# A change to a kernel

A Trainium2 kernel in Tile. Each change is traced through the code before it is run; then its result is given, and at the end why.

## The inputs

From the reference program:

~~~python
D_MODEL = 2048
BATCH = 1
SEQ = 256
DEPTH = 1
MLA_HEADS = 8
QK_NOPE = 128
QK_ROPE = 64
V_HEAD = 128
Q_LORA = 512
KV_LORA = 512
ROPE_THETA = 10000.0
Q_BLOCK = 128
GDN_HEADS = 8
GDN_DK = 128
GDN_DV = 128
CONV_WIDTH = 4
CHUNK = 64
GDN_QK = GDN_HEADS * GDN_DK
GDN_V = GDN_HEADS * GDN_DV
CONV_CH = 2 * GDN_QK + GDN_V
D_FF = ((8 * D_MODEL // 3 + 255) // 256) * 256
EPS = 1e-6
IN_SIZES = (Q_LORA, KV_LORA, QK_ROPE, GDN_QK, GDN_QK, GDN_V, GDN_V, GDN_HEADS, GDN_HEADS, 2 * D_MODEL)
IN_WIDTH = Q_LORA + KV_LORA + QK_ROPE + 2 * GDN_QK + 2 * GDN_V + 2 * GDN_HEADS + 2 * D_MODEL
N_MIXERS = 3
EXPAND = 2
D_INNER = EXPAND * D_MODEL
CHUNK_2 = 128
A_GROUPS = 8
A_GROUP_DIM = D_INNER // A_GROUPS
B_GROUPS = 8
B_GROUP_DIM = D_INNER // B_GROUPS
POOL_WINDOWS = (2, 4, 8, 16)
C_GROUPS = len(POOL_WINDOWS)
C_GROUP_DIM = D_INNER // C_GROUPS
_drawn_inputs = setup_inputs
def setup_inputs(seed=0):
    out = dict(first_inputs(seed))
    for name, value in second_inputs(seed + 1).items():
        if name != "x":
            out[name + "_2"] = value
    return out
def setup_inputs(seed=0):
    import zlib
    import numpy as np
    out = dict(_drawn_inputs(seed))
    spreads = {}
    factors = {'b_ada': 5.264,
     'norm_mix': 8.0,
     'norm_ffn': 8.0,
     'q_a_norm': 8.0,
     'kv_a_norm': 8.0,
     'gdn_norm': 8.0,
     'a_v_gain_2': 6.228}
    for name, (base, spread) in spreads.items():
        noise = np.random.default_rng([zlib.crc32(name.encode()), seed]).standard_normal(out[name].shape)
        drawn = base * np.exp(spread * noise) if base else spread * noise
        out[name] = jnp.asarray(drawn.astype(out[name].dtype))
    for name, factor in factors.items():
        out[name] = (out[name] * factor).astype(out[name].dtype)
    return out
~~~

## The kernel

This version passes the check below. Parts that the changes do not touch are left out, as marked.

~~~python
import math
from collections import deque
from contextlib import ExitStack
import numpy as np
import concourse.bass as bass
import concourse.tile as tile
from concourse import mybir
from concourse._compat import with_exitstack
F32 = mybir.dt.float32
F32R = mybir.dt.float32r
I32 = mybir.dt.int32
AF = mybir.ActivationFunctionType
ALU = mybir.AluOpType
AX = mybir.AxisListType
PSUM = bass.MemoryType.PSUM
P = 128
T = 256
NT = T // P
D = 2048
KD = D // P
DFF = 5632
DIN = 4096
H = 8
EPS = 1e-6
NB = 512
NW = 64
NW2 = 4
BACKLOG = 2.5
APART = 8 * (16 * P + 16)
C_C, C_NMIX, C_NFFN, C_QN, C_KVN, C_CONV, C_BS, C_BADA = 0, 16, 32, 48, 52, 56, 152, 160
N_COLS = 224
K_ID, K_ONES, K_SEL, K_U = 0, 128, 256, 258
K_STRICT, K_AMASK, K_LEV = K_U + 128, K_U + 256, K_U + 640
K_ROPE = K_LEV + 256
N_CONST = K_ROPE + 128
# ... lines 36 to 57 left out
def two_pi_parts():
    rest, parts = 2.0 * math.pi, []
    for _ in range(3):
        e = math.floor(math.log2(rest)) - 11
        part = math.floor(rest / 2.0 ** e) * 2.0 ** e
        parts.append(part)
        rest -= part
    return parts
class Pace:
    def __init__(self):
        self.t = {"PE": 0.0, "ACT": 0.0, "DVE": 0.0, "POOL": 0.0, "SP": 0.0, "DMA": 0.0, "DGE": 0.0}
        self.written, self.read, self.alias = {}, {}, {}
        self.end = 0.0
    def key(self, ap):
        n = ap.tensor.name
        return self.alias.get(n, n)
    def dma(self, queue, nbytes, reads, writes):
        start = self.start("DMA", self.t[queue], reads, writes)
        self.t[queue] = start + 0.05
        self.t["DGE"] = max(self.t["DGE"], start) + 0.48
        self.t["DMA"] = max(self.t["DMA"], self.t["DGE"] + 0.65)
        self.op("DMA", max(nbytes / 360e3, 0.06), reads, writes, 0.4)
    def op(self, eng, cost, reads, writes, after=0.0):
        end = self.start(eng, self.t[eng], reads, writes) + cost
        self.t[eng] = end
        end += after
        for a in reads:
            self.read.setdefault(self.key(a), {})[eng] = end
        for a in writes:
            self.written[self.key(a)] = end, eng
            self.read[self.key(a)] = {}
        self.end = max(self.end, end)
        return end
    def start(self, eng, start, reads, writes):
        w = [self.key(a) for a in writes]
        for k in [self.key(a) for a in reads] + w:
            end, by = self.written.get(k, (0.0, eng))
            if by != eng or eng in ("DVE", "ACT"):
                start = max(start, end)
        for k in w:
            for by, end in self.read.get(k, {}).items():
                if by != eng:
                    start = max(start, end)
        return start
class Paced:
    def __init__(self, engine, name, pace):
        self.engine, self.name, self.pace = engine, name, pace
    def __getattr__(self, what):
        fn = getattr(self.engine, what)
# ... lines 107 to 143 left out
def block_kernel(ctx, tc, A):
    nc = tc.nc
    pace = Pace()
# ... lines 147 to 149 left out
    cp = ctx.enter_context(tc.tile_pool(name="cp", bufs=1))
    sp = ctx.enter_context(tc.tile_pool(name="sp", bufs=1))
    wk = ctx.enter_context(tc.tile_pool(name="wk", bufs=1))
    first_phase = ExitStack()
    p1 = first_phase.enter_context(tc.tile_pool(name="p1", bufs=1))
    ps_g = ctx.enter_context(tc.tile_pool(name="ps_g", bufs=4, space=PSUM))
    ps_m = ctx.enter_context(tc.tile_pool(name="ps_m", bufs=4, space=PSUM))
    dr = ctx.enter_context(tc.tile_pool(name="dr", bufs=1, space=bass.MemoryType.DRAM))
    count = [0]
    second = []
    def name(s):
        count[0] += 1
        return f"{s}_{count[0]}"
    def wt(shape=(P, NB), dt=F32, s="w"):
        return wk.tile(list(shape), dt, tag="w", bufs=NW, name=name(s))
    def wt2(shape=(P, NB), dt=F32, s="w"):
        return second[0].tile(list(shape), dt, tag="w2", bufs=NW2, name=name(s))
    def small(n, s="s"):
        return cp.tile([P, n], F32, tag=f"small{n}", bufs=3 if n >= 64 else 10, name=name(s))
    def keep(shape, s, dt=F32):
        return cp.tile(list(shape), dt, tag=s, bufs=1, name=s)
    def bc(ap, n):
        return ap.unsqueeze(len(ap.shape)).broadcast_to(list(ap.shape) + [n])
    def mid(ap, n):
        return ap.unsqueeze(1).broadcast_to([ap.shape[0], n, ap.shape[1]])
    now = [0.0]
    banks_free = [0.0] * 4
    def mbank(shape=(P, NB)):
        assert banks_free
        banks_free.remove(min(banks_free))
        return ps_m.tile(list(shape), F32, tag="m", name=name("m"))
    def full(n=1):
        return sum(b <= now[0] for b in banks_free) < n
    def done(n=1):
        for _ in range(n):
            banks_free.append(pace.end)
    cols = keep([P, N_COLS], "cols")
    sync.dma_start(out=cols, in_=A["cols"])
    con = keep([P, N_CONST], "con")
# ... lines 189 to 193 left out
    zero = keep([P, NB], "zero")
# ... lines 195 to 200 left out
    def rsqrt(m, n, s="rs", iters=3):
        t = cp.tile([P, n], I32, tag=f"rsi{n}", bufs=3, name=name("rsi"))
        y = small(n, s)
        a = small(n, "rsa")
        dve.tensor_scalar(out=t, in0=m.bitcast(I32), scalar1=1, scalar2=None, op0=ALU.logical_shift_right)
        dve.tensor_scalar(out=y.bitcast(I32), in0=t, scalar1=-1, scalar2=0x5F3759DF, op0=ALU.mult, op1=ALU.add)
        for _ in range(iters):
            dve.scalar_tensor_tensor(out=a, in0=y, scalar=-0.5, in1=y, op0=ALU.mult, op1=ALU.mult)
            dve.tensor_tensor(out=a, in0=a, in1=m, op=ALU.mult)
            dve.scalar_tensor_tensor(out=y, in0=a, scalar=1.5, in1=y, op0=ALU.add, op1=ALU.mult)
        return y
    def tanh_half(x, out):
        act.activation(out=out, in_=x, func=AF.Tanh, scale=0.5)
    def copy(out, x):
        act.activation(out=out, in_=x, func=AF.Copy)
    def split(src, s, alloc=None):
        alloc = alloc or wt
        h, l = alloc((P, 4, P), F32R, s + "h"), alloc((P, 4, P), F32R, s + "l")
        copy(h, src)
        dve.tensor_tensor(out=l, in0=src, in1=h.bitcast(F32), op=ALU.subtract)
        return h, l
    def tpose4(nat, n=4):
        b = mbank((P, 4, P))
        for k in range(n):
            pe.transpose(b[:, k, :], nat[:, k * P:(k + 1) * P] if len(nat.shape) == 2 else nat[:, k, :], ident)
        return b
    stream = deque()
    loaded = deque()
    ready = deque()
    RAW, AHEAD = 6, 4
    rings = {}
    def ring(x, s, n):
        rings[s] = rings.get(s, -1) + 1
        pace.alias[x.tensor.name] = f"{s}{rings[s] % n}"
    def load():
        while stream and len(loaded) + sum(r[0] == "side" for r in ready) < RAW:
            src, shape, fn, on_pe = stream.popleft()
            raw = None
            if src is not None:
                raw = sp.tile([P] + shape, F32, tag="raw", bufs=RAW, name=name("raw"))
                ring(raw, "raw", RAW)
                sync.dma_start(out=raw, in_=src)
            loaded.append((raw, fn, on_pe))
    def process():
        load()
        while loaded:
            raw, fn, on_pe = loaded.popleft()
            if on_pe:
                ready.append(("side", raw, fn))
                continue
            if fn is not None:
                pace.end = 0.0
                fn(raw)
                load()
                continue
            h = sp.tile(list(raw.shape), F32R, tag="wh", bufs=AHEAD, name=name("wh"))
            l = sp.tile(list(raw.shape), F32R, tag="wl", bufs=AHEAD, name=name("wl"))
            ring(h, "wh", AHEAD)
            ring(l, "wl", AHEAD)
            copy(h, raw)
            dve.tensor_tensor(out=l, in0=raw, in1=h.bitcast(F32), op=ALU.subtract)
            ready.append((h, l))
            load()
            return
    def sides():
        while ready and ready[0][0] == "side":
            _, raw, fn = ready.popleft()
            pace.end = 0.0
            fn(raw)
            load()
    late = []
    active = []
    ready_at = {}
    def spawn(g, first=False):
        ready_at[id(g)] = pace.end
        active.insert(0 if first else len(active), g)
    def spawn_first(g):
        spawn(g, True)
    def chains(force=False):
        if force:
            events = list(ready_at.values()) + banks_free + [pace.t["DVE"] - BACKLOG]
            events = [e for e in events if e > now[0]]
            now[0] = max(pace.t["PE"], min(events) if events else now[0])
        else:
            now[0] = pace.t["PE"]
        ran = True
        while ran:
            ran = False
            for g in list(active):
                if ready_at.get(id(g), 0.0) > now[0] or pace.t["DVE"] > now[0] + BACKLOG:
                    continue
                pace.end = 0.0
                r = next(g, "done")
                if r == "done":
                    active.remove(g)
                    del ready_at[id(g)]
                elif r != "wait":
                    ready_at[id(g)] = pace.end
                    ran = True
    def tick(mm):
        sides()
        while sum(r[0] != "side" for r in ready) < AHEAD and (stream or loaded):
            n = len(stream) + len(loaded)
            process()
            if n == len(stream) + len(loaded):
                break
        sides()
        now_, late[:] = late[:], []
        h, l = ready.popleft()
        mm(h, l, 0)
        for f in now_:
            pace.end = 0.0
            f()
        chains()
        mm(h, l, 1)
        chains()
    def idle():
        now_, late[:] = late[:], []
        for f in now_:
            pace.end = 0.0
            f()
        chains(True)
    def until(cond):
        n = 0
        while not cond():
            idle()
            n += 1
            assert n < 4000
    def settle():
        until(lambda: not late and not active)
    def gemm(units, stat, then, width=NB, halves=None):
        banks = [ps_g.tile([P, width], F32, tag="g", name=name("g")) for _ in range(NT)]
        for b in banks:
            ring(b, "g", 4)
        halves = halves or range(2 * units)
        for n in halves:
            u, i = n // 2, n % 2 * 2
            until(lambda: stat[u] is not None and None not in stat[u] and (stat is not hT or n < hready[0]))
            def mm(h, l, k):
                for t in range(NT):
                    xh, xl = stat[u][t]
                    first, last = n == halves[0] and k == 0, n == halves[-1] and k == 1
                    pe.matmul(banks[t], xh[:, i + k, :], h[:, k, :], start=first, stop=False)
                    pe.matmul(banks[t], xh[:, i + k, :], l[:, k, :], start=False, stop=False)
                    pe.matmul(banks[t], xl[:, i + k, :], h[:, k, :], start=False, stop=last)
            tick(mm)
        late.append(lambda: then(banks))
    def to_stat(dst, t, nat, s, alloc=None):
        while full():
            yield "wait"
        b = tpose4(nat)
        yield 0.0
        dst[t] = split(b, s, alloc)
        done()
        yield 0.6
    w_m = A["w_in_m"]
    NFIRST = 12
    def weights(src, halves=None):
        return [(src[n // 2, n % 2], [2, src.shape[4]], None, False) for n in halves or range(2 * src.shape[0])]
    def first_weights(b, halves):
        return weights(A["w_in_s"] if b == "s" else w_m[b], halves)
    acc = {}
    def matvec(n, src, step, end):
        st = {}
        def begin(_):
            while not banks_free:
                chains(True)
            st["b"] = mbank((P, n))
            pe.matmul(st["b"], ident, zero[:, 0:n], start=True, stop=False)
        def product(i):
            def fn(raw):
                for g in range(4):
                    k, at = step(i, g)
                    pe.matmul(st["b"][32 * g:32 * g + 1, at:at + NB // 2], cact[:, k:k + 1], raw[:, g, :],
                              start=False, stop=i == len(src) - 1)
            return fn
        def go():
            yield 0.0
            r = wt((P, n), s="rows")
            copy(r, st["b"])
            done()
            yield 0.0
            yield from end(r)
        return ([(None, None, begin, True)] + [(s, [4, NB // 2], product(i), True) for i, s in enumerate(src)]
                + [(None, None, lambda _: spawn_first(go()), True)])
    def ada_first(part):
        if part < 2:
            return matvec(NB // 2, [A["w_ada0"][part, k].rearrange("p a b n -> p (a b) n") for k in range(KD // 2)],
                          lambda i, g: (2 * i + g // 2, 0), lambda r: first_h(part, r))
        return matvec(NB // 2, [A["w_ada1"][part - 2, k].rearrange("p a (b n) -> p (a b) n", b=2) for k in range(KD)],
                      lambda i, g: (i, 0), lambda r: first_h(part, r))
    def ada(chunk, after):
        src = A["w_ada"][chunk - 2]
        return matvec(NB, [src[j, k].rearrange("p (a b) -> p a b", a=4) for j in range(2) for k in range(KD)],
                      lambda i, g: (i % KD, i // KD * (NB // 2)), lambda r: after(chunk, r))
    def ada_late(chunk):
        acc = []
        def begin(_):
            for j in range(4):
                acc.append(wt(s="acc"))
                pool.memset(acc[j], 0.0)
                sync.dma_start(out=acc[j][0:1], in_=A["b_ada"][chunk:chunk + 1, j * NB:(j + 1) * NB])
        def step(j, k):
            def fn(raw):
                for i in range(2):
                    dve.scalar_tensor_tensor(out=acc[2 * j + i], in0=raw[:, i, :], scalar=cact[:, k:k + 1],
                                             in1=acc[2 * j + i], op0=ALU.mult, op1=ALU.add)
            return fn
        def go():
            out = []
            for j in range(4):
                while full():
                    yield "wait"
                b = mbank()
                pe.matmul(b, ones, acc[j], start=True, stop=True)
                yield 0.0
                r = wt(s="modrow")
                copy(r, b)
                done()
                out.append(r)
                yield 0.0
            rows[chunk] = out
        return ([(None, None, begin, False)]
                + [(A["w_ada"][chunk - 2, j, k].rearrange("p (a b) -> p a b", a=2), [2, NB], step(j, k), False)
                   for j in range(2) for k in range(KD)]
                + [(None, None, lambda _: spawn_first(go()), False)])
    rows = {}
    def mod_rows(chunk, r):
        sel = wt((P, 4, P), s="sel")
        dve.tensor_copy(sel, bc(ident[:, ::32], P))
        bias = [wt(s="bias") for _ in range(4)]
        for j in range(4):
            sync.dma_start(out=bias[j], in_=A["b_ada"][chunk:chunk + 1, j * NB:(j + 1) * NB].broadcast_to([P, NB]))
        yield 0.0
        for j in range(4):
            while full():
                yield "wait"
            b = mbank((P, 2, NB // 2))
            for i in range(2):
                pe.matmul(b[:, i, :], sel[:, 2 * (j % 2) + i, :], r[:, j // 2 * (NB // 2):(j // 2 + 1) * (NB // 2)],
                          start=True, stop=True)
            yield 0.0
            dve.tensor_tensor(out=bias[j], in0=b.rearrange("p a b -> p (a b)"), in1=bias[j], op=ALU.add)
            done()
            yield 0.0
            act.activation(out=bias[j], in_=bias[j], func=AF.Copy, scale=0.5)
        rows[chunk] = bias
    def mod_cols(chunk, r):
        while full():
            yield "wait"
# ... lines 451 to 454 left out
        yield 0.0
        o = keep([P, KD], f"mod{chunk}")
        at = C_BADA + (chunk - 1) * KD
        dve.tensor_tensor(out=o, in0=b.rearrange("p a b c -> p (a b c)"), in1=cols[:, at:at + KD], op=ALU.add)
        done()
        yield 0.1
        rows[chunk] = o
    def merge(main, side, upto):
        out, n = [], 0
        for i, e in enumerate(main):
            out.append(e)
            m = min(len(side), -(-(i + 1) * len(side) // upto))
            out += side[n:m]
            n = m
        return out + side[n:]
    first_blocks = ["s"] + list(range(NFIRST))
    FIRST_ORDER = ["s", 0, 1, 2, 3, 4, ("q", 0), 5, ("q", 1), 6, ("kv", 0), 7, ("kv", 2), 8, 9, 10, 11]
    SECOND_ORDER = [12, 13, ("q", 2), ("kv", 1), ("kv", 3), 14, 15, 16, 17]
    SLICES = [[0], [1], [2, 3], [4, 5], [6, 7]]
    start = ada_first(0)
    stream.extend(start)
    main = [[e for b in first_blocks for e in first_weights(b, s)] for s in SLICES[:4]]
    stream.extend(merge(main[0], ada_first(1), len(main[0]) - 4))
    for s in range(1, 4):
        stream.extend(merge(main[s], ada_first(s + 1), len(main[s]) - 4))
    m = []
    for b in FIRST_ORDER:
        m += weights(A["w_u" + b[0]][b[1]]) if isinstance(b, tuple) else first_weights(b, SLICES[4])
    for b in SECOND_ORDER:
        m += weights(A["w_u" + b[0]][b[1]] if isinstance(b, tuple) else w_m[b])
    for w in ("w_o_mla", "w_o_gdn"):
        m += [e for j in range(4) for e in weights(A[w][j])]
    stream.extend(merge(m, ada(3, mod_cols) + ada(4, mod_cols) + ada(2, mod_rows), len(m) - 4))
    stream.extend([e for j in range(4) for e in weights(A["w_o"][j])])
    stream.extend(merge([e for j in range(2 * DFF // NB) for e in weights(A["w_gate_up"][j])], ada_late(5), 160))
    stream.extend([e for j in range(4) for e in weights(A["w_down"][j])])
    stream.extend([e for j in range(24) for e in weights(A["a_w_in"][j])])
    stream.extend([e for j in range(4) for e in weights(A["a_w_out"][j])])
    cact = keep([P, KD], "cact")
    tanh_half(cols[:, C_C:C_C + KD], cact)
    dve.tensor_scalar(out=cact, in0=cact, scalar1=0.5, scalar2=0.5, op0=ALU.mult, op1=ALU.add)
    dve.tensor_tensor(out=cact, in0=cact, in1=cols[:, C_C:C_C + KD], op=ALU.mult)
    ssb = [mbank((P, 4, P)) for _ in range(NT)]
    for t in range(NT):
        tot = wt((P, 4, P), s="sq")
        act.activation(out=tot, in_=xT[0][t], func=AF.Square)
        for u in range(1, 4):
            sq = wt((P, 4, P), s="sq")
            act.activation(out=sq, in_=xT[u][t], func=AF.Square)
            dve.tensor_tensor(out=tot, in0=tot, in1=sq, op=ALU.add)
        pe.matmul(ssb[t].rearrange("p a b -> p (a b)"), ones, tot.rearrange("p a b -> p (a b)"), start=True, stop=True)
    ms = wt((P, NT, P), s="ms")
    for t in range(NT):
        dve.tensor_reduce(out=ms[:, t, :], in_=ssb[t].rearrange("p k t -> p t k"), axis=AX.X, op=ALU.add)
    done(NT)
    dve.tensor_scalar(out=ms, in0=ms, scalar1=1.0 / D, scalar2=EPS, op0=ALU.mult, op1=ALU.add)
    rsb = wt((P, NT, P), s="rsb")
    tmp = wt((P, NT, P), s="tmp")
# ... lines 513 to 517 left out
    def scale_x(u):
        for t in range(NT):
            dve.tensor_tensor(out=xT[u][t], in0=xT[u][t], in1=mid(rsb[:, t, :], 4), op=ALU.mult)
    hT = [None] * 4
    hready = [0]
    def first_h(part, r):
        n = 2 if part < 2 else 4
        u = max(part - 1, 0)
        k0 = 2 if part == 1 else 0
        at = 4 * u + k0
        while full():
# ... lines 529 to 560 left out
            yield 0.0
        for t in range(NT):
            dve.tensor_tensor(out=hT[u][t][1][:, s], in0=xT[u][t][:, s], in1=hT[u][t][0][:, s].bitcast(F32),
                              op=ALU.subtract)
        hready[0] = 2 * u + 2 if part else 1
        yield 0.0
    load()
    for _ in start:
        raw, fn, _ = loaded.popleft()
        fn(raw)
        load()
    scale_x(0)
    until(lambda: hready[0])
    act.dma_start(out=con[:, K_U:], in_=A["const"][:, K_U:])
    pos = keep([P, NT], "pos", I32)
    act.dma_start(out=pos, in_=A["positions"])
    gnorm = keep([P, P], "gnorm")
    act.dma_start(out=gnorm, in_=A["gdn_norm"].broadcast_to([P, P]))
    headv = keep([P, 16], "headv")
    act.dma_start(out=headv, in_=A["headv"].broadcast_to([P, 16]))
    rope = keep([P, NT, 64], "rope")
    parts = two_pi_parts()
    def rope_tables():
        posf = small(NT, "posf")
        dve.tensor_copy(posf, pos)
        for t in range(NT):
            ang = small(64, "ang")
            q = small(64, "q")
            qh = small(64, "qh")
            r = rope[:, t, :]
            big = 1.5 * 2.0 ** 23
            dve.tensor_scalar(out=ang, in0=con[:, K_ROPE:K_ROPE + 64], scalar1=posf[:, t:t + 1], scalar2=None,
                              op0=ALU.mult)
            dve.scalar_tensor_tensor(out=q, in0=ang, scalar=1.0 / (2.0 * math.pi),
                                     in1=con[:, K_ROPE + 64:K_ROPE + 128], op0=ALU.mult, op1=ALU.add)
            dve.tensor_scalar(out=q, in0=q, scalar1=big, scalar2=None, op0=ALU.add)
            dve.tensor_scalar(out=q, in0=q, scalar1=big, scalar2=None, op0=ALU.subtract)
            dve.tensor_scalar(out=qh, in0=q, scalar1=big * 4096.0, scalar2=None, op0=ALU.add)
            dve.tensor_scalar(out=qh, in0=qh, scalar1=big * 4096.0, scalar2=None, op0=ALU.subtract)
            dve.tensor_tensor(out=q, in0=q, in1=qh, op=ALU.subtract)
            yield 1.0
            x = ang
            for part in parts:
                for m in (qh, q):
                    dve.scalar_tensor_tensor(out=r, in0=m, scalar=-part, in1=x, op0=ALU.mult, op1=ALU.add)
                    x = r
            dve.scalar_tensor_tensor(out=r, in0=con[:, K_ROPE + 64:K_ROPE + 128], scalar=2.0 * math.pi, in1=r,
                                     op0=ALU.mult, op1=ALU.add)
            dve.tensor_scalar(out=r, in0=r, scalar1=math.pi, scalar2=-math.pi, op0=ALU.min, op1=ALU.max)
            yield 1.0
        act.activation(out=rope, in_=rope, func=AF.Sin)
        yield 0.0
    def rotate(out, x, t, heads):
        sin = mid(rope[:, t, 0:32], heads)
        cos = mid(rope[:, t, 32:64], heads)
        x1, x2 = x[:, :, 0:32], x[:, :, 32:64]
        for o, a, b, op in ((out[:, :, 0:32], x1, x2, ALU.subtract), (out[:, :, 32:64], x2, x1, ALU.add)):
            tmp = wt((P, heads, 32), s="rt")
            dve.tensor_tensor(out=o, in0=a, in1=cos, op=ALU.mult)
            dve.tensor_tensor(out=tmp, in0=b, in1=sin, op=ALU.mult)
            dve.tensor_tensor(out=o, in0=o, in1=tmp, op=op)
            yield 1.0 if heads > 1 else 0.3
    def spread(ap):
        return bass.AP(tensor=ap.tensor, offset=ap.offset, ap=[[P, P], [APART, 4], [1, P]])
    def blocks16(ap):
        return bass.AP(tensor=ap.tensor, offset=ap.offset, ap=[[16 * P + 16, 32], [P, 16], [1, 16]])
    part = {}
    dblk = {}
    for g in range(4):
        for n in "mt":
            dblk[g, n] = dr.tile([4, APART], F32, name=f"dblk{n}{g}")
            act.dma_start(out=spread(dblk[g, n]), in_=zero.rearrange("p (a b) -> p a b", a=4))
    def partial(b, s):
        width = 80 if b == "s" else NB
        def then(banks):
            for t in range(NT):
                if s == 0:
                    part[b, t] = wt((P, width), s="part")
                    copy(part[b, t], banks[t])
                else:
                    dve.tensor_tensor(out=part[b, t], in0=part[b, t], in1=banks[t], op=ALU.add)
        gemm(4, hT, then, width=width, halves=SLICES[s])
    def last_quarter(b, then):
        def go(banks):
            for t in range(NT):
                dve.tensor_tensor(out=part[b, t], in0=part[b, t], in1=banks[t], op=ALU.add)
            then([part[b, t] for t in range(NT)])
        gemm(4, hT, go, width=80 if b == "s" else NB, halves=SLICES[4])
    spawn(rope_tables())
    for s in range(4):
        for i, b in enumerate(first_blocks):
            partial(b, s)
            if i == 1 and s:
                scale_x(s)
    smallp = keep([P, NT, 80], "smallp")
    kpT = [None] * NT
    def k_pe():
        for t in range(NT):
            kp = wt((P, 2, 64), s="kp")
            yield from rotate(kp[:, 0:1, :], smallp[:, t, 0:64].unsqueeze(1), t, 1)
            dve.tensor_copy(kp[:, 1, :], kp[:, 0, :])
            yield 0.1
            while full():
                yield "wait"
            b = mbank((P, P))
            pe.transpose(b, kp.rearrange("p a b -> p (a b)"), ident)
            yield 0.0
            k_ = keep([P, P], f"kpT{t}")
            copy(k_, b)
            done()
            kpT[t] = k_
            yield 0.0
    beta = keep([P, NT, H], "beta")
    beta_h = keep([P, NT, H], "beta_h")
    gcum = keep([P, NT, H], "gcum")
    expg = keep([P, NT, H], "expg")
    gl = keep([P, NT, H], "gl")
    gates_done = []
    def delta_gates():
# ... lines 680 to 707 left out
    def small_done(nat):
        for t in range(NT):
            dve.tensor_copy(smallp[:, t, :], nat[t])
        spawn(delta_gates())
        spawn(k_pe())
# ... lines 713 to 767 left out
    def spill(tiles, s):
        d = dr.tile([len(tiles), P, NB], F32, name=f"spill_{s}")
        for i, x in enumerate(tiles):
            sync.dma_start(out=d[i], in_=x)
        def back():
            out = [wt(s=s) for _ in tiles]
            for i, x in enumerate(out):
                sync.dma_start(out=x, in_=d[i])
            return out
        return back
# ... lines 778 to 806 left out
    def solve16(half):
        bl, tm, tt = inv[half][:3]
        for i in range(1, 16):
            dve.tensor_tensor(out=tt[:, 0:i, 0:i], in0=tm[:, 0:i, 0:i].rearrange("p j c -> p c j"),
                              in1=bl[:, i, 0:i].unsqueeze(1).broadcast_to([64, i, i]), op=ALU.mult)
            dve.tensor_reduce(out=tm[:, i, 0:i], in_=tt[:, 0:i, 0:i], axis=AX.X, op=ALU.add, negate=True)
            if i == 11:
                yield 1.8
        dve.tensor_copy(tt, tm.rearrange("p a b -> p b a"))
        yield 0.2
        inv[half].append("solved")
    small_cache = {}
    quarters = []
    FLIGHT = 2
    def bc_small(tile3, hs):
        key = (id(tile3), hs.start)
        if key not in small_cache:
            s = cp.tile([P, NT, 2], F32, tag="scol", bufs=14, name=name("scol"))
            dve.tensor_copy(s, tile3[:, :, hs])
            small_cache[key] = s
        return bc(small_cache[key].rearrange("p a b -> p (a b)"), P)
    def flat(x):
        return x.rearrange("p a b c -> p (a b) c")
    def gdn(nat, g):
# ... lines 831 to 913 left out
        rq = cp.tile([P, 4], F32, tag="rq", bufs=4, name=name("rq"))
# ... lines 915 to 923 left out
        L = wt(F4, s="L")
# ... lines 925 to 927 left out
        ld = dr.tile([4, APART], F32, name=f"ld{g}")
# ... lines 929 to 940 left out
        if q == 0:
            inv[half] = [p1.tile([64, 16, 16], F32, tag=f"inv{i}", bufs=1, name=name("inv")) for i in range(3)]
# ... lines 943 to 945 left out
        while half not in inv:
# ... lines 947 to 951 left out
        def masked(lev):
            o = wt(F4, s="Lb")
            dve.tensor_tensor(out=o, in0=L, in1=mid(con[:, K_LEV + lev * P:K_LEV + (lev + 1) * P], 4), op=ALU.mult)
            return o
# ... lines 956 to 966 left out
        for src, dst, n in ((tt, Dm, "m"), (tm, Dt, "t")):
            sync.dma_start(out=blocks16(dblk[g, n]), in_=src[32 * q:32 * q + 32])
        yield 0.0
        for src, dst, n in ((tt, Dm, "m"), (tm, Dt, "t")):
            sync.dma_start(out=dst, in_=spread(dblk[g, n]))
        yield 0.0
        for lev in range(2):
            while full():
                yield "wait"
            X = mbank(F4)
# ... lines 977 to 987 left out
            Y = mbank(F4)
            for s in range(4):
                pe.matmul(Y[:, s, :], Dt[:, s, :], Xs[:, s, :], start=True, stop=True)
            Z = mbank(F4)
# ... lines 992 to 1001 left out
        X = mbank((P, 4, hh))
# ... lines 1003 to 1011 left out
        Y = mbank((P, 4, hh))
# ... lines 1013 to 1018 left out
        while g not in vb or full(2):
# ... lines 1020 to 1036 left out
        S = mbank((P, 2, P))
# ... lines 1038 to 1080 left out
        while half not in zz:
# ... lines 1082 to 1098 left out
    scale = float(192 ** -0.5)
    amask = con[:, K_AMASK:K_AMASK + 3 * P]
    def mla_natural(banks, r, s):
        out = []
        for t in range(NT):
            nat = wt(s=s)
            act.activation(out=nat, in_=banks[t], func=AF.Copy, scale=r[:, t:t + 1])
            out.append(nat)
        return out
    def transposed(nat, s, out):
        for t in range(NT):
            while full():
                yield "wait"
            b = tpose4(nat[t])
            yield 0.0
            o = wt((P, 4, P), s=s)
            copy(o, b)
            done()
            out.append(o)
            yield 0.0
    def q_pe(nat):
        for t in range(NT):
            r = wt(s="qpr")
            yield from rotate(r.rearrange("p (h d) -> p h d", h=H), nat[t].rearrange("p (h d) -> p h d", h=H), t, H)
            o = []
            while full():
                yield "wait"
            b = tpose4(r)
            yield 0.0
            o = wt((P, 4, P), s="qpT")
            copy(o, b)
            done()
            qpT[t] = o
            yield 0.0
    heads = {}
    def attention(hb):
        hi = [wt((P, 4, P), F32R, "yah") for _ in range(NT)]
        lo = [wt((P, 4, P), F32R, "yal") for _ in range(NT)]
        for i in range(4):
            h = 4 * hb + i
            r0 = 64 * (h % 2)
            while (full() or None in qpT or None in kpT or len(heads["q", hb]) < 2 or len(heads["k", hb]) < 2
                   or ("v", hb) not in heads):
                yield "wait"
# ... lines 1143 to 1191 left out
    def z_block(half):
        def then(nat):
            def go():
                tiles = []
                for t in range(NT):
                    th = wt((P, 4, P), s="zth")
                    tanh_half(nat[t], th.rearrange("p a b -> p (a b)"))
                    yield 0.0
                    o = wt((P, 4, P), s="zz")
                    dve.scalar_tensor_tensor(out=o.rearrange("p a b -> p (a b)"),
                                             in0=th.rearrange("p a b -> p (a b)"),
                                             scalar=1.0, in1=nat[t], op0=ALU.add, op1=ALU.mult)
                    dve.tensor_tensor(out=o, in0=o, in1=mid(gnorm, 4), op=ALU.mult)
                    tiles.append(o.rearrange("p a b -> p (a b)"))
                    yield 1.2
                zz[half] = spill(tiles, f"z{half}")
                yield 0.0
            spawn(go())
        return then
    def gate_a(j):
        def then(nat):
            for t in range(NT):
                tanh_half(nat[t], nat[t])
                ma[j, t] = nat[t]
        return then
    def q_block(hb):
        def then(banks):
            heads["q", hb] = []
            spawn(transposed(mla_natural(banks, lora_r["cq"], "qn"), "qnT", heads["q", hb]))
        return then
    def k_block(hb):
        def then(banks):
            heads["k", hb] = []
            spawn(transposed(mla_natural(banks, lora_r["ck"], "kn"), "knT", heads["k", hb]))
        return then
    def v_block(hb):
        def then(banks):
            heads["v", hb] = mla_natural(banks, lora_r["ck"], "va")
            spawn(attention(hb))
        return then
# ... lines 1232 to 1248 left out
    def up_block(b):
        x, s = (cqT, "cq") if b[0] == "q" else (ckT, "ck")
        until(lambda: s in lora_r)
        gemm(1, x, thens[b])
# ... lines 1253 to 1257 left out
    def gate_b(into, j):
        def then(banks):
            for t in range(NT):
                into[j, t] = wt(s="gate")
                tanh_half(banks[t], into[j, t])
        return then
# ... lines 1264 to 1268 left out
    def out_a(j):
        def then(banks):
            for t in range(NT):
                dve.scalar_tensor_tensor(out=ma[j, t], in0=ma[j, t], scalar=1.0, in1=banks[t],
                                         op0=ALU.add, op1=ALU.mult)
        return then
# ... lines 1275 to 1277 left out
    def out_b(j):
        def then(banks):
            for t in range(NT):
                dve.scalar_tensor_tensor(out=gb[j, t], in0=gb[j, t], scalar=1.0, in1=banks[t],
                                         op0=ALU.add, op1=ALU.mult)
                dve.tensor_tensor(out=gb[j, t], in0=gb[j, t], in1=ma[j, t], op=ALU.add)
                spawn_first(to_stat(mixT[j], t, gb[j, t], "mix"))
        return then
    for j in range(4):
        gemm(2, ybT, out_b(j))
    x1d = dr.tile([4, NT, P, NB], F32, name="x1d")
# ... lines 1289 to 1291 left out
    def x1_block(j, xin):
        def then(banks):
            for t in range(NT):
                tmp = wt(s="gm")
                dve.tensor_tensor(out=tmp, in0=banks[t], in1=rows[2][j], op=ALU.mult)
                dve.tensor_tensor(out=xin[t], in0=xin[t], in1=tmp, op=ALU.add)
                act.activation(out=tmp, in_=xin[t], func=AF.Square, accum_out=ssn[:, t, j:j + 1])
                spawn_first(go(t))
        def go(t):
            while full():
                yield "wait"
            b = tpose4(xin[t])
            sync.dma_start(out=x1d[j, t], in_=xin[t])
            yield 0.0
            o = wt((P, 4, P), s="x1T")
            copy(o, b)
            done()
            x1T[j][t] = o
            yield 0.0
# ... lines 1311 to 1321 left out
    def rms_cols(ss3, n=D):
        tot = small(NT, "tot")
        dve.tensor_reduce(out=tot, in_=ss3, axis=AX.X, op=ALU.add)
        dve.tensor_scalar(out=tot, in0=tot, scalar1=1.0 / n, scalar2=EPS, op0=ALU.mult, op1=ALU.add)
        return tot
# ... lines 1327 to 1348 left out
    second.append(ctx.enter_context(tc.tile_pool(name="wk2", bufs=1)))
    NF = DFF // NB
    aT = [[None] * NT for _ in range(NF)]
    sg = {}
    def gate_ff(j):
        def then(banks):
            for t in range(NT):
                sg[j, t] = wt(s="sg")
                act.activation(out=sg[j, t], in_=banks[t], func=AF.Silu)
        return then
    def up_ff(j):
        def then(banks):
            for t in range(NT):
                dve.tensor_tensor(out=sg[j, t], in0=sg[j, t], in1=banks[t], op=ALU.mult)
                spawn(to_stat(aT[j], t, sg[j, t], "aT", wt2 if 2 * j + t < 2 else wt))
        return then
# ... lines 1365 to 1369 left out
    yd = dr.tile([4, NT, P, NB], F32, name="yd")
    gT = [[None] * NT for _ in range(4)]
    def x2_block(j, x1, fn, an):
        def then(banks):
            for t in range(NT):
                tmp = wt(s="gd")
                dve.tensor_tensor(out=tmp, in0=banks[t], in1=rows[5][j], op=ALU.mult)
                dve.tensor_tensor(out=tmp, in0=tmp, in1=x1[t], op=ALU.add)
                spawn(go(t, tmp))
        def go(t, tmp):
            y = wt(s="y3")
            dve.tensor_tensor(out=y, in0=tmp, in1=fn, op=ALU.mult)
            ya_ = wt(s="y3a")
            dve.tensor_tensor(out=ya_, in0=y, in1=an, op=ALU.mult)
            yield 1.2
            act.activation(out=tmp, in_=tmp, func=AF.Square, accum_out=ssx[:, t, j:j + 1])
            act.activation(out=x1[t], in_=y, func=AF.Square, accum_out=ssy[:, t, j:j + 1])
            sync.dma_start(out=yd[j, t], in_=y)
            yield from to_stat(gT[j], t, ya_, "gT")
# ... lines 1389 to 1394 left out
        fn, an = wt(s="fn"), wt(s="an")
# ... lines 1396 to 1405 left out
    def norms():
        dve.tensor_copy(r3, rsqrt(rms_cols(ssx), NT, "rx"))
        m3 = small(NT, "m3")
        dve.tensor_reduce(out=m3, in_=ssy, axis=AX.X, op=ALU.add)
        dve.tensor_tensor(out=m3, in0=m3, in1=r3, op=ALU.mult)
        dve.tensor_tensor(out=m3, in0=m3, in1=r3, op=ALU.mult)
        dve.tensor_scalar(out=m3, in0=m3, scalar1=1.0 / D, scalar2=EPS, op0=ALU.mult, op1=ALU.add)
        dve.tensor_tensor(out=rg, in0=rsqrt(m3, NT, "rh"), in1=r3, op=ALU.mult)
    ssv = keep([P, NT, 8], "ssv")
    vn = {}
    def v_gm(g):
        def then(banks):
            if g == 0:
                norms()
            for t in range(NT):
                vn[g, t] = wt(s="vn")
                act.activation(out=vn[g, t], in_=banks[t], func=AF.Gelu_apprx_tanh, scale=rg[:, t:t + 1])
            for t in range(NT):
                sq = wt(s="vsq")
                act.activation(out=sq, in_=vn[g, t], func=AF.Square, accum_out=ssv[:, t, g:g + 1])
        return then
# ... lines 1427 to 1449 left out
    def u_gm(g):
        def then(banks):
            us = []
            for t in range(NT):
                us.append(wt(s="u"))
                act.activation(out=us[t], in_=banks[t], func=AF.Gelu_apprx_tanh, scale=rg[:, t:t + 1])
            def go():
                for t in range(NT):
                    while (g, t) not in sv:
                        yield "wait"
                    dve.scalar_tensor_tensor(out=sv[g, t], in0=sv[g, t], scalar=cols[:, C_BS + g:C_BS + g + 1],
                                             in1=us[t], op0=ALU.add, op1=ALU.mult)
                    yield 0.6
            spawn(go())
        return then
    def gate_gm(g):
        def then(banks):
            ss = []
            for t in range(NT):
                ss.append(wt(s="sg"))
                act.activation(out=ss[t], in_=banks[t], func=AF.Silu, scale=rg[:, t:t + 1])
            def go(t):
                dve.tensor_tensor(out=sv[g, t], in0=sv[g, t], in1=ss[t], op=ALU.mult)
                yield 0.6
                yield from to_stat(yT[g], t, sv[g, t], "yT")
            for t in range(NT):
                spawn(go(t))
# ... lines 1477 to 1485 left out
    xo = {}
    def o_block(j, yr, fn):
        def then(banks):
            for t in range(NT):
                o = yr[t]
                dve.scalar_tensor_tensor(out=o, in0=o, scalar=r3[:, t:t + 1], in1=banks[t], op0=ALU.mult, op1=ALU.add)
                sq = wt(s="osq")
                act.activation(out=sq, in_=o, func=AF.Square, accum_out=sso[:, t, j:j + 1])
                xo[j, t] = wt(s="xo")
                dve.tensor_tensor(out=xo[j, t], in0=o, in1=fn, op=ALU.mult)
        return then
    for j in range(4):
        fn = wt(s="fn2")
# ... lines 1499 to 1514 left out
    def units(w, nb=NB):
        k, n = w.shape
        return w.reshape(k // (4 * P), 2, 2, P, n // nb, nb).transpose(4, 0, 1, 3, 2, 5)
    def col(v):
        return v.reshape(-1, P).T
# ... lines 1520 to 1568 left out
def kernel(**inputs):
# ... lines 1570 to 1573 left out
    for n, a in prepare(inputs).items():
        a = np.ascontiguousarray(a)
        arrays[f"in_{n}"] = a
        aps[n] = nc.dram_tensor(f"in_{n}", a.shape, mybir.dt.from_np(a.dtype), kind="ExternalInput").ap()
    aps["out"] = nc.dram_tensor("out_0", (NT, P, D), F32, kind="ExternalOutput").ap()
# ... lines 1579 to 1583 left out
~~~

## The check

Each version is built for the chip and then run in the instruction-level simulator with its race detector on. The run must end, and the outputs must be finite and agree with the reference within bounds. A version can fail by a data race, a semaphore race, a deadlock, NaN or inf, wrong values, a read of memory that it has not written, or a refusal by the build. The simulator fills memory that was never written with NaN and refuses most reads of bytes that still belong to an earlier tile. Tile gives a tile its slot at its first write; tiles of one tag take their slots in the order in which the code first writes them, while other ready work may be reordered; a deadlock over slots is found when the kernel is built.

## Change 1, to the kernel above

~~~diff
--- before.py
+++ after.py
@@ -233,21 +233,18 @@
         rings[s] = rings.get(s, -1) + 1
         pace.alias[x.tensor.name] = f"{s}{rings[s] % n}"
     def load():
-        while stream and len(loaded) + sum(r[0] == "side" for r in ready) < RAW:
-            src, shape, fn, on_pe = stream.popleft()
+        while stream and len(loaded) < RAW:
+            src, shape, fn = stream.popleft()
             raw = None
             if src is not None:
                 raw = sp.tile([P] + shape, F32, tag="raw", bufs=RAW, name=name("raw"))
                 ring(raw, "raw", RAW)
                 sync.dma_start(out=raw, in_=src)
-            loaded.append((raw, fn, on_pe))
+            loaded.append((raw, fn))
     def process():
         load()
         while loaded:
-            raw, fn, on_pe = loaded.popleft()
-            if on_pe:
-                ready.append(("side", raw, fn))
-                continue
+            raw, fn = loaded.popleft()
             if fn is not None:
                 pace.end = 0.0
                 fn(raw)
@@ -262,12 +259,6 @@
             ready.append((h, l))
             load()
             return
-    def sides():
-        while ready and ready[0][0] == "side":
-            _, raw, fn = ready.popleft()
-            pace.end = 0.0
-            fn(raw)
-            load()
     late = []
     active = []
     ready_at = {}
@@ -298,13 +289,8 @@
                     ready_at[id(g)] = pace.end
                     ran = True
     def tick(mm):
-        sides()
-        while sum(r[0] != "side" for r in ready) < AHEAD and (stream or loaded):
-            n = len(stream) + len(loaded)
+        while len(ready) < AHEAD and (stream or loaded):
             process()
-            if n == len(stream) + len(loaded):
-                break
-        sides()
         now_, late[:] = late[:], []
         h, l = ready.popleft()
         mm(h, l, 0)
@@ -353,10 +339,14 @@
         dst[t] = split(b, s, alloc)
         done()
         yield 0.6
+    def spread(ap):
+        return bass.AP(tensor=ap.tensor, offset=ap.offset, ap=[[P, P], [APART, 4], [1, P]])
+    def blocks16(ap):
+        return bass.AP(tensor=ap.tensor, offset=ap.offset, ap=[[16 * P + 16, 32], [P, 16], [1, 16]])
     w_m = A["w_in_m"]
     NFIRST = 12
     def weights(src, halves=None):
-        return [(src[n // 2, n % 2], [2, src.shape[4]], None, False) for n in halves or range(2 * src.shape[0])]
+        return [(src[n // 2, n % 2], [2, src.shape[4]], None) for n in halves or range(2 * src.shape[0])]
     def first_weights(b, halves):
         return weights(A["w_in_s"] if b == "s" else w_m[b], halves)
     acc = {}
@@ -381,8 +371,8 @@
             done()
             yield 0.0
             yield from end(r)
-        return ([(None, None, begin, True)] + [(s, [4, NB // 2], product(i), True) for i, s in enumerate(src)]
-                + [(None, None, lambda _: spawn_first(go()), True)])
+        return ([(None, None, begin)] + [(s, [4, NB // 2], product(i)) for i, s in enumerate(src)]
+                + [(None, None, lambda _: spawn_first(go()))])
     def ada_first(part):
         if part < 2:
             return matvec(NB // 2, [A["w_ada0"][part, k].rearrange("p a b n -> p (a b) n") for k in range(KD // 2)],
@@ -420,10 +410,10 @@
                 out.append(r)
                 yield 0.0
             rows[chunk] = out
-        return ([(None, None, begin, False)]
-                + [(A["w_ada"][chunk - 2, j, k].rearrange("p (a b) -> p a b", a=2), [2, NB], step(j, k), False)
+        return ([(None, None, begin)]
+                + [(A["w_ada"][chunk - 2, j, k].rearrange("p (a b) -> p a b", a=2), [2, NB], step(j, k))
                    for j in range(2) for k in range(KD)]
-                + [(None, None, lambda _: spawn_first(go()), False)])
+                + [(None, None, lambda _: spawn_first(go()))])
     rows = {}
     def mod_rows(chunk, r):
         sel = wt((P, 4, P), s="sel")
@@ -470,13 +460,21 @@
     first_blocks = ["s"] + list(range(NFIRST))
     FIRST_ORDER = ["s", 0, 1, 2, 3, 4, ("q", 0), 5, ("q", 1), 6, ("kv", 0), 7, ("kv", 2), 8, 9, 10, 11]
     SECOND_ORDER = [12, 13, ("q", 2), ("kv", 1), ("kv", 3), 14, 15, 16, 17]
+    pos = keep([P, NT], "pos", I32)
+    gnorm = keep([P, P], "gnorm")
+    headv = keep([P, 16], "headv")
+    dblk = {(g, n): dr.tile([4, APART], F32, name=f"dblk{n}{g}") for g in range(4) for n in "mt"}
+    others = [(con[:, K_U:], A["const"][:, K_U:]), (pos, A["positions"]),
+              (gnorm, A["gdn_norm"].broadcast_to([P, P])), (headv, A["headv"].broadcast_to([P, 16]))]
+    others += [(spread(d), zero.rearrange("p (a b) -> p a b", a=4)) for d in dblk.values()]
+    others = [(None, None, lambda _, x=x: sync.dma_start(out=x[0], in_=x[1])) for x in others]
     SLICES = [[0], [1], [2, 3], [4, 5], [6, 7]]
     start = ada_first(0)
     stream.extend(start)
     main = [[e for b in first_blocks for e in first_weights(b, s)] for s in SLICES[:4]]
     stream.extend(merge(main[0], ada_first(1), len(main[0]) - 4))
     for s in range(1, 4):
-        stream.extend(merge(main[s], ada_first(s + 1), len(main[s]) - 4))
+        stream.extend(merge(main[s], ada_first(s + 1) + (others if s == 2 else []), len(main[s]) - 4))
     m = []
     for b in FIRST_ORDER:
         m += weights(A["w_u" + b[0]][b[1]]) if isinstance(b, tuple) else first_weights(b, SLICES[4])
@@ -494,6 +492,12 @@
     tanh_half(cols[:, C_C:C_C + KD], cact)
     dve.tensor_scalar(out=cact, in0=cact, scalar1=0.5, scalar2=0.5, op0=ALU.mult, op1=ALU.add)
     dve.tensor_tensor(out=cact, in0=cact, in1=cols[:, C_C:C_C + KD], op=ALU.mult)
+    def firsts(n):
+        for _ in range(n):
+            load()
+            raw, fn = loaded.popleft()
+            fn(raw)
+        load()
     ssb = [mbank((P, 4, P)) for _ in range(NT)]
     for t in range(NT):
         tot = wt((P, 4, P), s="sq")
@@ -503,6 +507,7 @@
             act.activation(out=sq, in_=xT[u][t], func=AF.Square)
             dve.tensor_tensor(out=tot, in0=tot, in1=sq, op=ALU.add)
         pe.matmul(ssb[t].rearrange("p a b -> p (a b)"), ones, tot.rearrange("p a b -> p (a b)"), start=True, stop=True)
+        firsts(2 + t)
     ms = wt((P, NT, P), s="ms")
     for t in range(NT):
         dve.tensor_reduce(out=ms[:, t, :], in_=ssb[t].rearrange("p k t -> p t k"), axis=AX.X, op=ALU.add)
@@ -564,20 +569,9 @@
                               op=ALU.subtract)
         hready[0] = 2 * u + 2 if part else 1
         yield 0.0
-    load()
-    for _ in start:
-        raw, fn, _ = loaded.popleft()
-        fn(raw)
-        load()
+    firsts(len(start) - 5)
     scale_x(0)
     until(lambda: hready[0])
-    act.dma_start(out=con[:, K_U:], in_=A["const"][:, K_U:])
-    pos = keep([P, NT], "pos", I32)
-    act.dma_start(out=pos, in_=A["positions"])
-    gnorm = keep([P, P], "gnorm")
-    act.dma_start(out=gnorm, in_=A["gdn_norm"].broadcast_to([P, P]))
-    headv = keep([P, 16], "headv")
-    act.dma_start(out=headv, in_=A["headv"].broadcast_to([P, 16]))
     rope = keep([P, NT, 64], "rope")
     parts = two_pi_parts()
     def rope_tables():
@@ -620,16 +614,7 @@
             dve.tensor_tensor(out=tmp, in0=b, in1=sin, op=ALU.mult)
             dve.tensor_tensor(out=o, in0=o, in1=tmp, op=op)
             yield 1.0 if heads > 1 else 0.3
-    def spread(ap):
-        return bass.AP(tensor=ap.tensor, offset=ap.offset, ap=[[P, P], [APART, 4], [1, P]])
-    def blocks16(ap):
-        return bass.AP(tensor=ap.tensor, offset=ap.offset, ap=[[16 * P + 16, 32], [P, 16], [1, 16]])
     part = {}
-    dblk = {}
-    for g in range(4):
-        for n in "mt":
-            dblk[g, n] = dr.tile([4, APART], F32, name=f"dblk{n}{g}")
-            act.dma_start(out=spread(dblk[g, n]), in_=zero.rearrange("p (a b) -> p a b", a=4))
     def partial(b, s):
         width = 80 if b == "s" else NB
         def then(banks):
@@ -646,12 +631,12 @@
                 dve.tensor_tensor(out=part[b, t], in0=part[b, t], in1=banks[t], op=ALU.add)
             then([part[b, t] for t in range(NT)])
         gemm(4, hT, go, width=80 if b == "s" else NB, halves=SLICES[4])
-    spawn(rope_tables())
     for s in range(4):
         for i, b in enumerate(first_blocks):
             partial(b, s)
             if i == 1 and s:
                 scale_x(s)
+    spawn(rope_tables())
     smallp = keep([P, NT, 80], "smallp")
     kpT = [None] * NT
     def k_pe():
~~~

### Trace

1. The hunks in order.
   - `load`, `process` and `weights` use 3-tuples, and `load` counts only `len(loaded) < RAW`.
   - `sides` is gone, so `tick` runs matvec functions inside `process`.
   - `spread` and `blocks16` move up.
   - `matvec` and `ada_late` drop their flag.
   - `pos`, `gnorm`, `headv` and `dblk` are declared early. Twelve DMAs become stream entries `others`, issued on sync with slice 2.
   - `firsts` runs 2 and then 3 start entries between the two `ssb` matmuls, then `len(start) - 5`.
   - The act DMAs go away.
   - `spawn(rope_tables())` moves from before the slice loop to after it.

2. Tuple shapes. Printed producers are `weights`, `matvec`, `ada_late` and `others`, and each yields three fields. The consumers `load`, `process` and `firsts` unpack three, then two. These agree.

3. Raw slots, tag `raw`, 6 slots. Can `load` write a seventh tile before the first is read? `firsts` loads up to 6 entries, the first being `begin` with no raw, so 5 raws. Each pop runs `fn(raw)` before the next `load()`. In `process`, both branches emit their reads of `raw` before `load()`. At most 6 raws are unread in program order. For `wh` and `wl`, `while len(ready) < AHEAD` allows a new pair only with at most 3 unread pairs in `ready`, so 4 slots suffice.

4. Start entries. `ada_first(0)` gives 1 + 8 + 1 = 10 entries, and 2 + 3 + 5 = 10. `cact` is complete before the `ssb` loop. `begin` takes one bank beside the two `ssb` banks, so 3 of 4. The first writes run `ssb[0]`, matvec bank, `ssb[1]`, with no fifth tile before the reductions. The tenth entry, which spawns `go`, runs in the last `firsts`, after `first_h` is defined. This closes.

5. Matvec inside `process`. Its products read `cact` and `raw` only. Running up to 4 weight halves earlier, can `first_h` precede the scaling it relies on? `main[1]` has 13 entries and its side entries end after the ninth; minus 4 that is near the fifth or sixth tick, while `scale_x(1)` follows the second. In `main[2]` there are 26 main entries and 18 + 12 side entries over 22. The 18 end at main entry 14, near tick 10 with the lookahead, and `scale_x(2)` follows tick 4. `main[3]` ends its matvec at entry 22, also past tick 4. The gate `n < hready[0]` in `gemm` still covers the slices. `begin` keeps `while not banks_free: chains(True)`, and nothing in the printed code recurses from there into `process`. Some bank holders in `gdn` are left out and are not judged.

6. `others`. Each lambda binds `x=x`. The sync DMAs write `con[:, K_U:]`, `pos`, `gnorm`, `headv` and the eight `dblk` tensors. All 12 entries are placed before the last 4 entries of `main[2]`, so they are emitted before slice 3 ends. Every printed reader (`rope_tables`, `z_block`, `gdn`) is emitted after the slices. Tile tracks the write-to-read dependency and supplies the semaphore. The operands are those of the old act DMAs, and the Trainium skill (DMA: Bandwidth & Descriptors) puts both SP and ACT on HWDGE. This closes.

7. `rope`. Who writes it before each reader? The writer is the generator `rope_tables`, with five `next` calls: posf and angle work for t=0; `r` for t=0; angle work for t=1; `r` for t=1; then `act.activation(out=rope, in_=rope, func=AF.Sin)`. The sine is taken only in the fifth. The reader `k_pe` calls `rotate`, which reads `rope[:, t, 0:32]` and `rope[:, t, 32:64]`. Its only waits are `while full()`, after the rotation. There is no flag for rope. Tile orders a read after writes already emitted, so a read emitted earlier takes what stands there.

8. Formerly the generator had all four slices, 13 + 13 + 26 + 26 = 78 ticks, to finish. Now it is spawned just before the last quarter, whose first block is `"s"`. That block has halves `[6, 7]`: two ticks and four `chains()` calls, with matmuls only 80 wide. Its result function runs in `late` after the first `mm` of block 0, and `small_done` then does `spawn(k_pe())`. So the writer gets about four calls before the reader is spawned.

9. Does list order save it? `rope_tables` stands ahead of `k_pe` in `active`, but `chains` skips a generator with `ready_at > now[0]` and goes on to the next. Each rope step is 7 or 8 small dependent DVE operations, about 1 µs as `yield 1.0` suggests, and its `ready_at` is its modelled end. The exact costs sit in the omitted `__getattr__`, so this is an estimate. Let T be the start of block `"s"`.
   - The late adds of block 11 take DVE to about T+1.3. Rope step 1 ends near T+2.4.
   - The 80-wide `mm` calls pass in roughly 0.5 µs each, so the other three calls of `"s"` find rope not ready.
   - `process` adds a 1024-element subtract per tick, about 1.1 µs each. Near T+3.3, `small_done` runs with DVE near T+5.4, which becomes the `ready_at` of `k_pe`.
   - Rope step 2 is emitted there and ends near T+6.4.
   - Near T+5.9 `k_pe` is ready, rope is not, and DVE is within `BACKLOG`, unless the omitted `delta_gates` fills it.

   `k_pe` would then rotate with rope at step 2 of 5.

10. What is read? After step 2, `rope[:, 0, :]` holds range-reduced angles within ±π, written and finite, but without the sine. `kpT[0]` would be built from angles in place of sin and cos, while `q_pe`, which runs later, would use the finished table. Scores for 128 keys would be wrong. Had only step 1 been emitted, the same read would meet unwritten memory, but the count above puts step 2 first.

11. Can an `until` fill the gap? `gemm` for `"s"` waits for `hready[0] > 6`. Part 4 is now spawned several ticks before slice 3 ends, so that condition probably holds already and gives no `idle` rounds. Printed lines between the spawn and `small_done` contain no `settle()`; lines 713 to 767, 1232 to 1248 and 1253 to 1257, among others, are left out.

12. Weighing. Tuples, slots, banks, early DMAs and scaling order close. What remains is the late spawn of `rope_tables` with an unguarded reader spawned two ticks later. It depends on pacing costs not printed, so it is likely but not certain. The forecast is finite, wrong key rotation and outputs outside the bounds. An unwritten read is the lesser alternative.

Verdict before the run: it gives wrong values (chance of passing: 40 in 100).

### Result

The version read memory that it had not written, or went out of bounds.

~~~text
RuntimeError: Attempt to read data for sbuf tensor rope_234 (id: 51) accessed memory that's uninitialized
~~~

## Trying a fix

Steps 7 to 9 found the late, unguarded `rope_tables`; `rope_234` is the `rope` tile. Step 10 overlooked that `k_pe` also rotates t=1, whose `rope[:, 1, :]` is unwritten until writer step 4. The message gives no t. Readers need an earlier spawn after `others`, and a flag in `rotate`.

~~~diff
--- before.py
+++ after.py
@@ -574,4 +574,5 @@
     until(lambda: hready[0])
     rope = keep([P, NT, 64], "rope")
+    rope_done = []
     parts = two_pi_parts()
     def rope_tables():
@@ -604,6 +605,9 @@
             yield 1.0
         act.activation(out=rope, in_=rope, func=AF.Sin)
+        rope_done.append(True)
         yield 0.0
     def rotate(out, x, t, heads):
+        while not rope_done:
+            yield "wait"
         sin = mid(rope[:, t, 0:32], heads)
         cos = mid(rope[:, t, 32:64], heads)
@@ -637,5 +641,6 @@
             if i == 1 and s:
                 scale_x(s)
-    spawn(rope_tables())
+        if s == 2:
+            spawn(rope_tables())
     smallp = keep([P, NT, 80], "smallp")
     kpT = [None] * NT
~~~

All twelve `others` precede the last four entries of slice 2, so `con` and `pos` are written before the spawn. Slice 3 offers 26 ticks, or 52 `chains()` calls, for five writer steps. The flag holds both `k_pe` and `q_pe` until the sine is emitted. The remaining risk is a changed tile order causing a deadlock over slots, or a fault in left-out lines that the first one hid; both look limited. Chance of passing: 85 in 100.

The patched version passed the check.

The pass confirms that, with the writer spawned after slice 2 and `rotate` waiting on `rope_done`, no read meets unwritten bytes; the patched version was not run on a chip. It cures the fault: the flag alone orders both `k_pe` and `q_pe` after the `Sin`. "Readers need an earlier spawn" is therefore too strong by the code, though neither hunk was tested alone. The patch gives up the spawn after the slices.

## Why change 1 failed

The rule comes from the code and the message: Tile orders accesses by the order of emission, so a read emitted before its write takes whatever the bytes hold. List order in `active` does not protect it. Before the change, the lead of 78 ticks protected these lines, with no flag.

A chip would be harmed: its instruction order would be the same, so the keys, if `k_pe` was the reader, would be rotated with leftover bytes (not run).

The trace in hindsight. Steps 7 to 9 reached the cause, but step 10 chose the wrong symptom. From a reconstructed timeline ("Rope step 2 is emitted there and ends near T+6.4") it took `rope[:, 0, :]` as written and concluded finite wrong values. That timeline used estimated costs but was treated as fixing which step had been emitted.

Even on the assumed order, the t=1 read needed its own check. An unwritten read had two ways in: at most step 1 emitted before the t=0 read, or at most step 3 before the t=1 read. A finite result needed both slices to be written before their reads. The message does not tell which slice was hit.

Also, the simulator stops at an unwritten read before any output is compared, so wrong values from t=0 would be reported only if the t=1 read was written too; step 12 ranked the outcomes without that check. The tick counts of step 8 stand. Step 1 misplaces the second call of `firsts`: `firsts(2 + t)` follows each `ssb` matmul, so 2 start entries run between the two matmuls and 3 after the second; the bank order in step 4 is unchanged. Step 5 is off by one in two places: by `merge`, the 18 matvec entries end at main entry 13 in `main[2]` (ceil(13 * 30 / 22) = 18) and at entry 21 in `main[3]` (ceil(21 * 18 / 22) = 18), not at 14 and 22; its conclusion about the scaling order is unchanged.

To carry over. When a change moves the spawn of a generator that fills a buffer in several steps, look for a flag that every reader waits on. If there is none, check each slice the reader takes against the step that writes it, for every loop index.
